# A change to a kernel

A Trainium2 kernel in raw Bass. Each change is traced through the code before it is run; then its result is given, and at the end why.

## The inputs

From the reference program:

~~~python
D_MODEL = 1024
BATCH = 1
SEQ = 512
DEPTH = 2
CHUNK = 64
Q_BLOCK = 128
CONV_K = 4
EPS = 1e-6
GLA_HEADS = 4
GLA_DK = 64
GLA_DV = 128
GLA_QK = GLA_HEADS * GLA_DK
GLA_WIDTH = GLA_HEADS * GLA_DV
GLA_GATE_RANK = 16
GLA_GATE_TEMP = 16.0
DIFF_HEADS = 4
DIFF_DH = 64
DIFF_DV = 2 * DIFF_DH
DIFF_QK = DIFF_HEADS * 2 * DIFF_DH
DIFF_WIDTH = DIFF_HEADS * DIFF_DV
MIX_WIDTH = GLA_WIDTH + DIFF_WIDTH
GLA_CONV_WIDTH = 2 * GLA_QK + GLA_WIDTH
SPLIT_SIZES = (GLA_QK, GLA_QK, GLA_WIDTH, GLA_GATE_RANK, GLA_WIDTH,
               DIFF_QK, DIFF_QK, DIFF_WIDTH, DIFF_WIDTH)
IN_WIDTH = 2 * GLA_QK + 2 * GLA_WIDTH + GLA_GATE_RANK + 2 * DIFF_QK + 2 * DIFF_WIDTH
DEPTH_2 = 1
CHUNK_2 = 128
A_WIDTH = D_MODEL
A_HEADS = 8
A_HEAD_DIM = A_WIDTH // A_HEADS
B_WIDTH = D_MODEL
B_GROUPS = 16
B_GROUP_DIM = B_WIDTH // B_GROUPS
CONV_WIDTH = 3
D_FF = ((8 * D_MODEL // 3 + 127) // 128) * 128
N_IN = 2 * A_WIDTH + 3 * B_WIDTH + 2 * D_MODEL
_drawn_inputs = setup_inputs
def setup_inputs(seed=0):
    out = dict(first_inputs(seed))
    for name, value in second_inputs(seed + 1).items():
        if name != "x":
            out[name + "_2"] = value
    return out
def setup_inputs(seed=0):
    import zlib
    import numpy as np
    out = dict(_drawn_inputs(seed))
    spreads = {}
    factors = {'norm_g': 7.128,
     'w_gk': 3.165,
     'b_gk': 8.0,
     'gla_norm_g': 8.0,
     'qn_g': 8.0,
     'kn_g': 8.0,
     'lam_q1': 5.909,
     'lam_k1': 4.574,
     'lam_q2': 4.798,
     'lam_k2': 6.183,
     'diff_norm_g': 8.0,
     'sgu_norm_2': 200.0,
     'sgu_b_2': 200.0,
     'ffn2_norm_2': 83.912,
     'ffn1_norm_2': 8.0,
     'ffn1_w_in_2': 2.867,
     'ffn1_w_out_2': 2.875,
     'mix_norm_2': 5.925}
    for name, (base, spread) in spreads.items():
        noise = np.random.default_rng([zlib.crc32(name.encode()), seed]).standard_normal(out[name].shape)
        drawn = base * np.exp(spread * noise) if base else spread * noise
        out[name] = __import__('jax').numpy.asarray(drawn.astype(out[name].dtype))
    for name, factor in factors.items():
        out[name] = (out[name] * factor).astype(out[name].dtype)
    return out
~~~

## The kernel

This version passes the check below. Parts that the changes do not touch are left out, as marked.

~~~python
import math
from contextlib import ExitStack
import numpy as np
import concourse.bass as bass
import concourse.mybir as mybir
F32 = mybir.dt.float32
F32R = mybir.dt.float32r
ALU = mybir.AluOpType
ACT = mybir.ActivationFunctionType
AX_X = mybir.AxisListType.X
P = 128
D = 1024
S = 512
KT = D // P
TB = S // P
EPS = 1e-6
LAYERS = 2
CHUNK = 64
NCH = S // CHUNK
HEADS = 4
DK = 64
RANK = 16
CONV_K = 4
GLA_QK = 256
# ... lines 25 to 28 left out
CW = 16 * P
# ... lines 30 to 40 left out
CHUNK0 = {"layer0": 0, "layer1": L_UNITS, "ffn1": 2 * L_UNITS}
CHUNK0["mixer"] = CHUNK0["ffn1"] + FFN_CHUNKS
CHUNK0["ffn2"] = CHUNK0["mixer"] + M_UNITS
STEPS = HEADS * TB
# ... lines 45 to 52 stand in the diff
             for j in range(n) for p in range(4)]
    after = {}
    def put(n, *stage):
        after.setdefault(n, []).append(stage)
# ... lines 57 to 102 left out
def build(nc, ins, out):
    ctx = ExitStack()
    with ctx:
        def sem(name):
            return ctx.enter_context(nc.semaphore(name))
# ... lines 108 to 115 left out
        def sb(name, shape, dt=F32):
# ... lines 117 to 120 left out
        ps = ctx.enter_context(nc.psum_tensor("ps", [P, 8, 512], F32))
        x = sb("x", [P, KT, S])
        xh = sb("xh", [P, KT, S], F32R)
        xl = sb("xl", [P, KT, S], F32R)
        raw = [sb(f"raw{u}", [P, CW]) for u in range(2)]
        wh = [sb(f"wh{u}", [P, CW], F32R) for u in range(2)]
        wl = [sb(f"wl{u}", [P, CW], F32R) for u in range(2)]
        ones = sb("ones", [P, P])
        ident = sb("ident", [P, P])
# ... lines 130 to 133 left out
        sumsq = sb("sumsq", [P, S])
        sq = sb("sq", [P, 2, S])
        tmp = sb("tmp", [P, 2, S])
# ... lines 137 to 139 left out
        mod = sb("mod", [P, LAYERS, 24])
        b_ada = sb("b_ada", [P, LAYERS, 24])
        norm_g = sb("norm_g", [P, LAYERS, KT])
        gains = sb("gains", [P, 4, KT])
        c_col = sb("c_col", [P, KT])
        c_act = sb("c_act", [P, KT])
        conv_w = sb("conv_w", [P, LAYERS, KT, CONV_K])
        conv2_w = sb("conv2_w", [P, KT, 3])
        sgu_g = sb("sgu_g", [P, KT])
        qk_g = sb("qk_g", [P, LAYERS, 2])
        qkg = sb("qkg", [P, LAYERS])
        lam_in = sb("lam_in", [P, LAYERS, 4, DK])
        lam_p = sb("lam_p", [P, LAYERS, 2, DK])
        lam_s = sb("lam_s", [P, LAYERS, 2])
        lam_e = sb("lam_e", [P, LAYERS, 2])
        neglam = sb("neglam", [P, LAYERS])
        o_g = sb("o_g", [P, LAYERS, 2, P])
        wgk = sb("wgk", [RANK + 1, LAYERS, GLA_QK])
        glr = sb("glr", [32, S])
        wr_raw = sb("wr_raw", [P, LAYERS, KT, RANK])
        arena = cursor[0]
        def place(name, shape, dt=F32):
            n = (4 * int(np.prod(shape[1:])) + 31) // 32 * 32
# ... lines 163 to 169 stand in the diff
        u_in = place("u_in", [P, KT, S + CONV_K - 1])
        at_conv = cursor[0]
        conv = place("conv", [P, KT, S])
        q = place("q", [P, HEADS, S])
        k_tok = place("k_tok", [P, TB, WIDTH])
        at_kf = cursor[0]
        kf = place("kf", [P, HEADS, S])
        at_v = cursor[0]
        v = place("v", [P, TB, WIDTH])
        at_zg = cursor[0]
        zg = place("zg", [P, TB, 2 * WIDTH])
        at_p = cursor[0]
        prob = place("prob", [P, 2, 2, S])
        attn_t = place("attn_t", [P, 2, S])
        at_od = cursor[0]
        o_diff = place("o_diff", [P, TB, WIDTH])
        ss_qk = place("ss_qk", [P, 2, TB, 8])
        r_qk = place("r_qk", [P, 2, TB, 8])
        nrq = place("nrq", [P, TB, 8])
        smax = place("smax", [P, 2, 2])
        nbias = place("nbias", [P, 2, 2])
        zs = place("zs", [P, 2, 2])
        rz = place("rz", [P, 2, 2])
        ss_o = place("ss_o", [P, 2, TB, HEADS])
        sd_o = place("sd_o", [P, 2, TB, HEADS])
        r_o = place("r_o", [P, 2, TB, HEADS])
        aend = place("aend", [P, 2, NCH])
# ... lines 197 to 204 left out
        o_gla = at("o_gla", [P, TB, WIDTH], F32, at_conv + 4 * S * 4)
        o = (o_gla, o_diff)
        acc_late = at("acc_late", [P, 4 * D], F32, at_zg)
        ada_late = [at(f"ada_late{n}", [P, D], F32, (at_od, at_od + 4 * D, at_v, at_v + 4 * D)[n])
                    for n in range(4)]
        cursor[0] = arena
        fh = place("fh", [P, FT, S], F32R)
        fl = place("fl", [P, FT, S], F32R)
        gate = place("gate", [P, 2, S])
        cursor[0] = arena
        at_v2 = cursor[0]
        v2 = place("v2", [P, TB, D])
        u2 = place("u2", [P, KT, S])
        bh = at("bh", [P, KT, S], F32R, at_v2)
        bl = at("bl", [P, KT, S], F32R, at_v2 + KT * S * 4)
        ah = place("ah", [P, KT, S], F32R)
        al = place("al", [P, KT, S], F32R)
        at_m = cursor[0]
        cv = place("cv", [P, KT, S])
        mh = at("mh", [P, KT, S], F32R, at_m)
        at_ml = cursor[0]
        ml = place("ml", [P, KT, S], F32R)
        ws_t = at("ws_t", [P, KT, P], F32, at_ml)
        bs = at("bs", [P, KT, P], F32, at_ml + 4096)
        v2_sq = at("v2_sq", [P, D], F32, at_ml + 8192)
        ss_v = at("ss_v", [P, 3, TB], F32, at_ml + 12288)
        gc = place("gc", [P, 2, S])
        tpad = place("tpad", [P, 2, S + 2])
        y = at("y", [P, KT, S], F32, arena)
        raw_landed = [sem(f"raw_landed{u}") for u in range(2)]
# ... lines 235 to 239 left out
        small_in = sem("small_in")
        x_in = sem("x_in")
        c_in = sem("c_in")
        mod_in = sem("mod_in")
        mod_ready = sem("mod_ready")
        xn_ready = sem("xn_ready")
# ... lines 246 to 258 stand in the diff
        lam_exp = sem("lam_exp")
        x_ready = sem("x_ready")
        sq_ready = sem("sq_ready")
# ... lines 262 to 332 left out
        for l in range(LAYERS):
            segments += [(ins[f"layer{l}_stream"], L_UNITS, CW)]
        segments += [(ins["ffn1_in_stream"], FT, CW), (ins["ffn1_out_stream"], 2 * KT, FW),
                     (ins["mixer_stream"], M_UNITS, CW),
                     (ins["ffn2_in_stream"], FT, CW), (ins["ffn2_out_stream"], 2 * KT, FW)]
        CHUNKS = sum(count for _, count, _ in segments)
        small = [
            (gains, ins["gains"]),
            (conv_w, ins["conv_w"]), (conv2_w, ins["conv2_w"]), (sgu_g, ins["sgu_g"]), (qk_g, ins["qk_g"]),
            (wr_raw, ins["w_lr"]),
        ]
        N_SMALL = 16 * (len(small) + 3 + LAYERS)
        @block.sync
        def _(sp):
            sp.dma_start(c_col[:], ins["c_col"]).then_inc(c_in, 16)
# ... lines 348 to 356 stand in the diff
                    sp.dma_start(raw[u][:, 0:size], dram[i * 2 + u]).then_inc(raw_landed[u], 16)
            chunk = 0
            for dram, count, size in segments:
                if chunk == 0:
                    with sp.Fori(0, count // 2 - 1) as i:
                        load_pair(dram[2:], size, i, 2)
                else:
                    with sp.Fori(0, count // 2) as i:
                        load_pair(dram, size, i, chunk)
                chunk += count
            for k in range(KT):
                sp.wait_ge(y_ready, k + 1)
                sp.dma_start(out[:, k], y[:, k]).then_inc(y_out, 16)
            sp.wait_ge(y_out, 16 * KT)
        @block.gpsimd
        def _(pool):
            nc.gpsimd.memset(ones[:], 1.0).then_inc(pool_step, 1)
# ... lines 374 to 380 stand in the diff
                                    pattern=[[-1, P]], channel_multiplier=1).then_inc(pool_step, 1)
            def split(size, i, chunk, u):
                pool.wait_ge(w_high, i * 2 + (chunk + u + 1))
                nc.gpsimd.tensor_tensor(wl[u][:, 0:size], raw[u][:, 0:size], wh[u][:, 0:size].bitcast(F32),
# ... lines 385 to 388 left out
                    for u in range(2):
                        split(size, i, chunk, u)
                chunk += count
# ... lines 392 to 408 stand in the diff
                ins_.then_inc(act_step, 1)
                act.wait_ge(act_step, chain[0])
            def take_high(chunk, i=0):
                if isinstance(i, int) and chunk >= CHUNKS:
                    return
                u = chunk % 2
                act.wait_ge(raw_landed[u], i * 16 + (16 * (chunk // 2) + 16))
# ... lines 416 to 421 stand in the diff
                la, k, col, _ = ADA_LATE_PIECES[n]
                if n >= 4:
                    act.wait_ge(late_used, n - 3)
                act.dma_start(ada_late[n % 4][:], ins["w_ada"][la, k, :, col:col + D]
# ... lines 426 to 436 left out
            def output_squares(n, unit, chunk, count):
                for j in range(count):
# ... lines 439 to 442 left out
                    if j < count - 1:
                        take_high(chunk + j + 2)
                        squares(n, (2 * j + 1,))
            def norm(n, splits=True):
                act.wait_ge(norm_ss, n + 1)
                nc.scalar.activation(norm_sd[:], ps[:, 6, 0:TB], ACT.Sqrt, bias=eps[:, 0:1],
                                     scale=1.0 / D).then_inc(norm_root, 1)
# ... lines 450 to 463 stand in the diff
                take_high(first + 1)
                if splits:
                    for k in range(KT):
                        high(f"norm{n}", k, xh[:, k])
            def high(name, k, dst):
                at_ = SPLIT0[name] + k
                act.wait_ge(tmp_ready, at_ + 1)
# ... lines 471 to 476 stand in the diff
                def empty(stage, j, t):
                    unit = unit0 + PART0[stage] + j
                    u = unit % 2
                    act.wait_ge(tile_done, 2 * unit + t + 1)
                    if t:
                        take_high(unit + 2)
                    bank = ps[:, 2 * u + t]
                    if stage == "conv":
                        dst = u_in[:, 2 * j + t, CONV_K - 1:]
                    elif stage == "q":
                        dst = q[:, 2 * j + t]
                    else:
                        dst = {"k": k_tok, "v": v, "z": zg}[stage][:, 2 * t:2 * t + 2, 256 * j:256 * j + 256]
                        bank = bank.rearrange("p (b c) -> p b c", b=2)
                    nc.scalar.activation(dst, bank, ACT.Copy).then_inc(banks_free[u], 1)
                def mix_highs(j):
                    g, tb = j // TB, j % TB
                    act.wait_ge(o_turned, l * 8 + j + 1)
                    nc.scalar.activation(xh[:, 4 * g:4 * g + 4, tb * P:tb * P + P],
                                         ps[:, 4 + j % 4].rearrange("p (h c) -> p h c", h=4),
                                         ACT.Copy).then_inc(mix_high, 1)
# ... lines 498 to 508 left out
                def copy_turned(s):
# ... lines 510 to 513 left out
                    nc.scalar.activation(attn_t[:, s % 2, 0:n], ps[:, 6, 0:n], ACT.Copy
                                         ).then_inc(at_copied, 1)
                def copy_o(s):
                    qb, h = s // HEADS, s % HEADS
                    act.wait_ge(pv_done, l * STEPS + s + 1)
                    nc.scalar.activation(o_diff[:, qb, h * P:h * P + P], ps[:, 7, 0:P],
                                         ACT.Copy).then_inc(o_copied, 1)
                for stage, *at_ in ORDER:
# ... lines 522 to 524 left out
                    elif stage == "lr":
                        act.wait_ge(glr_done, l + 1)
                        nc.scalar.activation(glr[0:RANK], ps[0:RANK, 4], ACT.Copy).then_inc(glr_copied, 1)
# ... lines 528 to 533 left out
                    elif stage == "conv_act":
                        for m in at_[0]:
                            act.wait_ge(conv_done, l * KT + m + 1)
                            nc.scalar.activation(conv[:, m], conv[:, m], ACT.Silu).then_inc(conv_act, 1)
# ... lines 538 to 550 left out
                    elif stage == "turn_v":
                        tb = at_[0]
                        act.wait_ge(gv_turned, l * TB + tb + 1)
                        nc.scalar.activation(gv[:, tb], ps[:, 4 + tb % 2], ACT.Copy).then_inc(gv_ready, 1)
                    elif stage == "read_out":
                        tb = at_[0]
                        act.wait_ge(gla_o, l * TB + tb + 1)
                        nc.scalar.activation(o_gla[:, tb].rearrange("p (a b c) -> p a b c", a=2, b=2),
                                             ps[:, 6:8, 0:256].rearrange("p b (a c) -> p a b c", a=2),
                                             ACT.Copy).then_inc(gla_copied, 1)
# ... lines 561 to 567 left out
                    elif stage == "turn_keys":
                        for h in range(HEADS):
                            act.wait_ge(k_turned, l * HEADS + h + 1)
                            nc.scalar.activation(kf[:, h], ps[:, 4 + h], ACT.Copy).then_inc(kf_ready, 1)
# ... lines 572 to 582 left out
                    elif stage == "z_act":
# ... lines 584 to 587 left out
                        nc.scalar.activation(part, part, ACT.Silu).then_inc(z_act, 1)
# ... lines 589 to 595 left out
            def ffn(name, n):
# ... lines 597 to 599 left out
                with act.Fori(0, FT // 2) as i:
                    for u in range(2):
                        act.wait_ge(tile_done, i * 4 + (2 * unit + 2 * u + 1))
                        act.wait_ge(tmp_ready, i * 2 + (split + u - 1))
                        nc.scalar.activation(gate[:, u], ps[:, 2 * u], ACT.Silu).then_inc(ff_gate, 1)
# ... lines 605 to 631 left out
            act.dma_start(ws_t[:], ins["sgu_w_t"]).then_inc(sgu_in, 16)
# ... lines 633 to 650 left out
            with act.Fori(0, M_CX // 2) as i:
                for u in range(2):
                    act.wait_ge(tile_done, i * 4 + (2 * unit + 2 * u + 1))
                    act.wait_ge(m_prod, i * 2 + (u + 1))
                    nc.scalar.activation(gc[:, u], ps[:, 2 * u], ACT.Copy).then_inc(m_gc, 1)
# ... lines 656 to 668 left out
            for j in range(KT):
# ... lines 670 to 677 left out
                act.sem_inc(banks_free[0], 2)
# ... lines 679 to 687 left out
        def _(pe):
# ... lines 689 to 697 left out
            def feature_unit(i, unit, chunk, u, moving):
                claim(i, unit, u)
                chunk_ready(i, chunk, u)
                for t in range(2):
                    mh_, ml_ = moving[t]
                    for k in range(KT):
                        cols = slice((t * KT + k) * P, (t * KT + k + 1) * P)
# ... lines 705 to 707 left out
            def token_block(u, tb):
                cols = slice(tb * P, tb * P + P)
                dst = ps[:, 2 * u + tb // 2, (tb % 2) * 256:(tb % 2) * 256 + 256]
# ... lines 711 to 724 left out
            def first_feature_unit(unit, chunk, moving, low0):
                claim(0, unit, 0)
                chunk_ready(0, chunk, 0)
                for k in range(KT):
                    pe.wait_ge(low_ready, low0 + k + 1)
                    for t in range(2):
                        cols = slice((t * KT + k) * P, (t * KT + k + 1) * P)
                        last = products(ps[:, t], (wh[0][:, cols], wl[0][:, cols]),
# ... lines 733 to 735 left out
            def first_token_unit(unit, chunk, low0):
                claim(0, unit, 0)
                chunk_ready(0, chunk, 0)
                for k in range(KT):
                    pe.wait_ge(low_ready, low0 + k + 1)
                    w = slice(k * 256, k * 256 + 256)
                    for tb in range(TB):
                        cols = slice(tb * P, tb * P + P)
                        dst = ps[:, tb // 2, (tb % 2) * 256:(tb % 2) * 256 + 256]
                        nc.tensor.matmul(dst, xh[:, k, cols], wh[0][:, w],
                                         start=(k == 0 and tb % 2 == 0), stop=False)
                        nc.tensor.matmul(dst, xl[:, k, cols], wh[0][:, w], start=False, stop=False)
                        last = nc.tensor.matmul(dst, xh[:, k, cols], wl[0][:, w], start=False,
# ... lines 749 to 752 left out
                with pe.Fori(0, count // 2) as i:
                    for u in range(2):
                        body(i, unit, chunk, u)
# ... lines 756 to 764 stand in the diff
                    nc.tensor.matmul(ps[:, 6, tb:tb + 1], sumsq[:, tb * P:tb * P + P], ones[:, 0:1],
                                     start=(tb == 0), stop=False)
                pe.wait_ge(sq_ready, (n + 1) * KT)
                for tb in range(TB):
                    last = nc.tensor.matmul(ps[:, 6, tb:tb + 1], sq[:, 1, tb * P:tb * P + P], ones[:, 0:1],
                                            start=False, stop=(tb == TB - 1))
                last.then_inc(norm_ss, 1)
            def norm_spread(n):
                pe.wait_ge(diag_ready, n + 1)
                nc.tensor.matmul(ps[:, 7], ones[:], sq[:, 1], start=True,
                                 stop=True).then_inc(norm_bc, 1)
            def norm(n):
                norm_sums(n)
                norm_spread(n)
            pe.wait_ge(consts, N_CONST)
# ... lines 780 to 801 stand in the diff
                    if (stage, j) == ("conv", 0):
                        if p == 0:
                            first_feature_unit(unit0, unit0, (xh, xl), SPLIT0[f"norm{l}"])
# ... lines 805 to 808 left out
                    if stage in ("conv", "q"):
                        for k in range(half * KT // 2, (half + 1) * KT // 2):
                            cols = slice((t * KT + k) * P, (t * KT + k + 1) * P)
                            last = products(ps[:, 2 * u + t], (wh[u][:, cols], wl[u][:, cols]),
# ... lines 813 to 815 left out
                    if half:
                        last.then_inc(tile_done, 1)
                out_unit = unit0 + L_UNITS - L_OUT
                def turn_output(j):
                    g, tb = j // TB, j % TB
                    pe.wait_ge(o_normed, l * 8 + j + 1)
                    for h in range(HEADS):
                        last = nc.tensor.transpose(ps[:, 4 + j % 4, h * P:h * P + P],
                                                   o[g][:, tb, h * P:h * P + P], ident[:])
                    last.then_inc(o_turned, 1)
                def first_out(ks):
                    for u in range(2):
                        for t in range(2):
                            for k in ks:
                                cols = slice((t * KT + k) * P, (t * KT + k + 1) * P)
                                last = products(ps[:, 2 * u + t], (wh[u][:, cols], wl[u][:, cols]),
                                                (xh[:, k], xl[:, k]), k == 0, k == KT - 1)
                            if ks[-1] == KT - 1:
# ... lines 834 to 884 left out
                for stage, *at_ in ORDER:
# ... lines 886 to 912 left out
                    elif stage == "turn_k":
                        pe.wait_ge(conv_act, l * KT + 4)
                        pe.wait_ge(decay_exp, 2 * l + 2)
                        for tb in range(TB):
                            for p in range(2):
                                c0 = (tb % 2) * 256 + p * P
                                last = nc.tensor.transpose(ps[:, 6 + tb // 2, c0:c0 + P],
                                                           conv[:, 2 + p, tb * P:tb * P + P], ident[:])
                        last.then_inc(gk_turned, 1)
                    elif stage == "turn_v":
# ... lines 923 to 927 left out
                        for h in range(HEADS):
                            last = nc.tensor.transpose(ps[:, 4 + tb % 2, h * P:h * P + P],
                                                       conv[:, 4 + h, tb * P:tb * P + P], ident[:])
# ... lines 931 to 938 left out
                    elif stage == "q_sums":
                        pe.wait_ge(q_sq, (l + 1) * HEADS)
                        pe.wait_ge(state_ready, (l + 1) * NCH)
                        for h in range(HEADS):
                            for tb in range(TB):
                                last = nc.tensor.matmul(ps[:, 5, tb * 8 + 2 * h:tb * 8 + 2 * h + 2],
                                                        (sq, tmp)[h // 2][:, h % 2, tb * P:tb * P + P],
                                                        inhalf[:], start=True, stop=True)
                        if l == 0:
                            pe.wait_ge(ada_sum, 3)
                            for m in range(32):
                                last = nc.tensor.matmul(ps[:, 5, 64 + m:65 + m],
                                                        acc_late[:, m * P:m * P + P], ones[:, 0:1],
                                                        start=True, stop=True)
                        last.then_inc(q_ss, 1)
                    elif stage == "turn_keys":
                        pe.wait_ge(k_normed, l + 1)
                        pe.wait_ge(gla_copied, (l + 1) * TB)
                        for h in range(HEADS):
                            for tb in range(TB):
                                last = nc.tensor.transpose(ps[:, 4 + h, tb * P:tb * P + P],
                                                           k_tok[:, tb, h * P:h * P + P], ident[:])
# ... lines 961 to 990 left out
            def ffn(name, n):
# ... lines 992 to 1000 left out
                def output_tile(i, m, low0=None):
                    claim(i, unit, m)
                    for half in range(2):
                        pe.wait_ge(w_ready, i * 4 + (chunk + 2 * m + half + 1))
                        for kk in range(FH):
# ... lines 1006 to 1008 left out
                            cols = slice(kk * P, kk * P + P)
# ... lines 1010 to 1061 left out
        def _(dve):
            chain = [0]
            def link(ins_):
                chain[0] = chain[0] + 1
                ins_.then_inc(dve_step, 1)
                dve.wait_ge(dve_step, chain[0])
            def low(name, k, dst, hi):
                at_ = SPLIT0[name] + k
                dve.wait_ge(high_ready, at_ + 1)
                nc.vector.tensor_tensor(dst, tmp[:, k % 2], hi.bitcast(F32), ALU.subtract).then_inc(low_ready, 1)
# ... lines 1072 to 1075 left out
            def add_square(n, m):
# ... lines 1077 to 1084 left out
                if m == KT - 2:
                    dve.wait_ge(sq_used, at_ + 1)
                    dve.sem_inc(sumsq_ready, 1)
            def norm_head(n):
                dve.wait_ge(norm_root, n + 1)
                dve.sem_inc(sq_used, 1)
# ... lines 1091 to 1094 left out
            def norm(n, gain, shift=None):
# ... lines 1096 to 1098 left out
                for k in range(KT):
# ... lines 1100 to 1106 left out
                    if shift is None:
                        nc.vector.scalar_tensor_tensor(out=tmp[:, k % 2], in0=x[:, k],
                                                       scalar=gain[:, k:k + 1], in1=ps[:, 7],
                                                       op0=ALU.mult, op1=ALU.mult).then_inc(tmp_ready, 1)
                    else:
                        link(nc.vector.tensor_tensor(tmp[:, k % 2], x[:, k], ps[:, 7], ALU.mult))
                        nc.vector.tensor_scalar(tmp[:, k % 2], tmp[:, k % 2], gain[:, k:k + 1],
                                                shift[:, k:k + 1], ALU.mult, ALU.add).then_inc(tmp_ready, 1)
# ... lines 1115 to 1118 left out
            def residual(n, unit, scale_of, whole_unit):
                for m in range(KT):
# ... lines 1121 to 1125 left out
                    nc.vector.scalar_tensor_tensor(out=x[:, m], in0=ps[:, 2 * u + t], scalar=scale_of(m),
                                                   in1=x[:, m], op0=ALU.mult, op1=ALU.add
                                                   ).then_inc(x_ready, 1)
                    dve.wait_ge(x_ready, (n - 1) * KT + m + 1)
                    dve.sem_inc(banks_free[u], 2 if whole_unit else 1)
            for u in range(2):
                dve.sem_inc(banks_free[u], 2)
# ... lines 1133 to 1135 left out
            for h in range(2):
                rows = slice(h * 64, h * 64 + 64)
                nc.vector.memset(inchunk[rows, h:h + 1], 1.0 / 16).then_inc(consts, 1)
# ... lines 1139 to 1145 stand in the diff
                if before is None:
                    ins_ = nc.vector.tensor_scalar(dst, w, c_act[:, k:k + 1], None, ALU.mult)
                else:
                    dve.wait_ge(used, before)
# ... lines 1150 to 1168 stand in the diff
            def rank_zeros():
                link(nc.vector.memset(wr_h[:].bitcast(F32), 0.0))
                link(nc.vector.memset(wr_l[:].bitcast(F32), 0.0))
            def rank_weights(l):
                link(nc.vector.tensor_copy(wr_h[:, :, 0:RANK], wr_raw[:, l]))
                nc.vector.tensor_tensor(wr_l[:, :, 0:RANK], wr_raw[:, l], wr_h[:, :, 0:RANK].bitcast(F32),
# ... lines 1175 to 1177 left out
            def spread_x(ks):
                for k in ks:
                    nc.vector.tensor_tensor(xn[:, k], x[:, k], ps[:, 7], ALU.mult).then_inc(xn_ready, 1)
            def first_low(k):
                dve.wait_ge(high_ready, k + 1)
                nc.vector.tensor_tensor(xl[:, k], tmp[:, k % 2], xh[:, k].bitcast(F32), ALU.subtract
                                        ).then_inc(low_ready, 1)
# ... lines 1185 to 1200 stand in the diff
                if k >= 2:
                    dve.wait_ge(low_ready, k - 1)
                nc.vector.tensor_scalar(tmp[:, k % 2], xn[:, k], mod[:, 0, 8 + k:9 + k], mod[:, 0, k:k + 1],
                                        ALU.mult, ALU.add).then_inc(tmp_ready, 1)
# ... lines 1205 to 1210 left out
            dve.wait_ge(small_in, N_SMALL)
            nc.vector.tensor_tensor(qkg[:], qk_g[:, :, 0], qk_g[:, :, 1], ALU.mult).then_inc(dve_step, 1)
            nc.vector.tensor_tensor(lam_p[:], lam_in[:, :, 0:4:2], lam_in[:, :, 1:4:2], ALU.mult
# ... lines 1214 to 1218 left out
            link(nc.vector.tensor_scalar(qkg[:], qkg[:], DK ** -0.5, None, ALU.mult))
            nc.vector.tensor_reduce(lam_s[:], lam_p[:], AX_X, ALU.add).then_inc(lam_ready, 1)
            for l in range(LAYERS):
                link(nc.vector.tensor_scalar(o_g[:, l, 1], o_g[:, l, 1], 1.0 - lam_init(l), None, ALU.mult))
            for l in range(LAYERS):
                unit0 = UNIT0[f"layer{l}"]
                if l:
                    norm(l, mod[:, l, 8:16], mod[:, l, 0:8])
                if l == 0:
                    dve.wait_ge(lam_exp, 1)
                    for ll in range(LAYERS):
                        link(nc.vector.scalar_tensor_tensor(out=neglam[:, ll:ll + 1], in0=lam_e[:, ll, 1:2],
                                                            scalar=-lam_init(ll), in1=lam_e[:, ll, 0:1],
                                                            op0=ALU.add, op1=ALU.subtract))
# ... lines 1233 to 1262 left out
                def combine(s):
# ... lines 1264 to 1268 left out
                    nc.vector.scalar_tensor_tensor(out=prob[:, s % 2, 0, 0:n], in0=prob[:, s % 2, 0, 0:n],
                                                   scalar=rz[:, s % 2, 0:1], in1=prob[:, s % 2, 1, 0:n],
                                                   op0=ALU.mult, op1=ALU.add).then_inc(attn_ready, 1)
# ... lines 1272 to 1278 left out
                for stage, *at_ in ORDER:
                    if stage == "ada":
                        if l == 0:
# ... lines 1282 to 1286 left out
                            if n == ADA_LATE - 1:
                                dve.wait_ge(late_used, ADA_LATE)
                                dve.sem_inc(ada_sum, 1)
# ... lines 1290 to 1312 left out
                    elif stage == "outer":
# ... lines 1314 to 1317 left out
                        for p in range(2):
                            if c == 0:
                                ins_ = nc.vector.tensor_copy(states[:, 0, p], ps[:, 4, p * 256:p * 256 + 256])
                            else:
                                ins_ = nc.vector.scalar_tensor_tensor(
                                    out=states[:, c, p], in0=states[:, c - 1, p], scalar=aend[:, p, c:c + 1],
                                    in1=ps[:, 4 + c % 2, p * 256:p * 256 + 256], op0=ALU.mult, op1=ALU.add)
# ... lines 1325 to 1327 left out
                    elif stage == "gla_ss":
                        dve.wait_ge(gla_copied, l * TB + at_[0] + 1)
                        head_sums(0, at_[0])
                        if at_[0] == TB - 1:
                            dve.sem_inc(o_var, 1)
                    elif stage == "q_squares":
                        for h in range(HEADS):
                            copied("q", h // 2, h % 2)
                            nc.vector.tensor_tensor((sq, tmp)[h // 2][:, h % 2], q[:, h], q[:, h], ALU.mult
# ... lines 1337 to 1339 left out
                    elif stage == "k_sums":
# ... lines 1341 to 1343 left out
                        link(nc.vector.tensor_reduce(ss_qk[:, 0].rearrange("p b g -> p (b g)"),
                                                     k_sq[:].rearrange("p b (g d) -> p (b g) d", d=DK),
                                                     AX_X, ALU.add))
                    elif stage == "qk_norm":
                        dve.wait_ge(q_ss, l + 1)
# ... lines 1349 to 1356 stand in the diff
                        keys = k_tok[:].rearrange("p b (g d) -> p (b g) d", d=DK)
                        rk = r_qk[:, 0].rearrange("p b g -> p (b g)").unsqueeze(2)
                        nc.vector.tensor_tensor(keys, keys, rk.to_broadcast([P, TB * 8, DK]), ALU.mult
# ... lines 1360 to 1372 left out
                    elif stage == "gated":
                        g, tb = at_
                        if g == 1 and tb == 0:
                            dve.sem_inc(o_var, 1)
# ... lines 1377 to 1384 left out
                if l + 1 < LAYERS:
# ... lines 1386 to 1388 left out
                residual(l + 1, unit0 + L_UNITS - L_OUT, lambda m: mod[:, l, 16 + m:17 + m], False)
            def ffn(name, n, gain):
# ... lines 1391 to 1393 left out
                with dve.Fori(0, FT // 2) as i:
                    for u in range(2):
# ... lines 1396 to 1401 left out
                        dve.sem_inc(banks_free[u], 2)
# ... lines 1403 to 1413 left out
            dve.sem_inc(m_prod, 2)
# ... lines 1415 to 1419 left out
            dve.sem_inc(m_root_in, 1)
# ... lines 1421 to 1424 left out
            dve.sem_inc(m_vn, 1)
            unit += M_V + M_U
            for j in range(M_CX):
# ... lines 1428 to 1431 left out
                dve.sem_inc(banks_free[u], 2)
                dve.sem_inc(m_prod, 1)
# ... lines 1434 to 1440 left out
            for h in range(KT):
# ... lines 1442 to 1447 left out
                dve.sem_inc(sgu_free, 1)
                nc.vector.tensor_tensor(tmp[:, h % 2], tmp[:, h % 2], u2[:, h], ALU.mult).then_inc(tmp_ready, 1)
# ... lines 1450 to 1452 left out
            for m in range(KT):
# ... lines 1454 to 1459 left out
                dve.sem_inc(banks_free[u], 1)
                low("gb", m, bl[:, m], bh[:, m])
            unit += M_GB
            for j in range(KT):
# ... lines 1464 to 1468 left out
                dve.sem_inc(banks_free[1], 2)
                nc.vector.tensor_tensor(tmp[:, j % 2], gc[:, 0], gc[:, 1], ALU.add).then_inc(tmp_ready, 1)
                dve.wait_ge(tmp_ready, SPLIT0["merge"] + j + 1)
                dve.sem_inc(m_sig_used, 2)
# ... lines 1473 to 1496 left out
def kernel(x, c, w_ada, b_ada, norm_g, w_in, conv_w, w_gk, b_gk, gla_norm_g, qn_g, kn_g, lam_q1, lam_k1,
# ... lines 1498 to 1520 left out
    at, cols = 0, {}
    for name, n in (("gq", 256), ("gk", 256), ("gv", 512), ("lr", RANK), ("gz", 512), ("dq", 512),
                    ("dk", 512), ("dv", 512), ("dz", 512)):
        cols[name] = slice(at, at + n)
# ... lines 1525 to 1542 left out
    ins = {name: nc.dram_tensor(name, a.shape, F32, kind="ExternalInput").ap() for name, a in arrays.items()}
# ... lines 1544 to 1547 left out
~~~

## The check

Each version is built for the chip and then run in the instruction-level simulator with its race detector on. The run must end, and the outputs must be finite and agree with the reference within bounds. A version can fail by a data race, a semaphore race, a deadlock, NaN or inf, wrong values, a read of memory that it has not written, or a refusal by the build. The simulator fills memory that was never written with NaN and refuses most reads of bytes that still belong to an earlier tile. The race detector takes semaphore waits and drains, with what follows from them, as order. Queue order serves between TensorE's matmuls and transposes, except in the row-tile case below; on another engine it does not order a compute instruction's write after an earlier compute instruction's read, whatever the distance. It also counts as data races, when nothing orders them, two engines on one PSUM bank and 32-partition quadrant, reads included; two matmuls from different row tiles of one tiling mode into one bank and quadrant; and two Pool instructions in which different Q7 cores both read or both write the same 16 partitions, the cores being counted from each operand's start partition. A wait on an engine's compute instruction covers its earlier compute instructions. Most reads of SBUF or PSUM bytes last written under another tensor's name are refused, padding included.

## Change 1, to the kernel above

~~~diff
--- before.py
+++ after.py
@@ -45,8 +45,7 @@
 ADA_LATE_PIECES = [(0, k, 2 * D, 0) for k in range(KT)] + \
                   [(1, k, part * D, (1 + part) * D) for k in range(KT) for part in range(3)]
 ADA_LATE = len(ADA_LATE_PIECES)
-ADA_PE = (0, 1, 3, 5)
-ADA_DVE = (2, 4, 6, 7)
+ADA_COLS = 4
 def layer_order():
     parts = [("part", stage, j, p) for stage, n in
              (("conv", L_CONV), ("q", L_Q), ("k", L_K), ("v", L_V), ("z", L_Z))
@@ -163,7 +162,7 @@
             t = at(name, shape, dt, cursor[0])
             cursor[0] += n
             return t
-        acc = place("ada_acc", [P, 2 * D])
+        c_wide = place("c_wide", [P, KT, 32])
         ada_w = [place(f"ada_w{k}", [P, 2 * D]) for k in range(KT)]
         xn = place("xn", [P, KT, S])
         cursor[0] = arena
@@ -246,13 +245,14 @@
         ada_landed = [sem(f"ada_landed{k}") for k in range(KT)]
         late_landed = [sem(f"late_landed{n}") for n in range(4)]
         late_used = sem("late_used")
-        ada_used = sem("ada_used")
         consts = sem("consts")
         dve_step = sem("dve_step")
         act_step = sem("act_step")
         pool_step = sem("pool_step")
         c_ready = sem("c_ready")
         ada_sum = sem("ada_sum")
+        ada_rows = sem("ada_rows")
+        rows_copied = sem("rows_copied")
         ada_cols = sem("ada_cols")
         ada_read = sem("ada_read")
         lam_ready = sem("lam_ready")
@@ -348,9 +348,9 @@
             sp.dma_start(x[:], ins["x_t"]).then_inc(x_in, 16)
             for k in range(KT):
                 sp.dma_start(ada_w[k][:], ins["w_ada"][0, k, :, 0:2 * D]).then_inc(ada_landed[k], 16)
-                if k == 1:
-                    sp.dma_start(raw[0][:], ins["layer0_stream"][0]).then_inc(raw_landed[0], 16)
-            sp.dma_start(raw[1][:], ins["layer0_stream"][1]).then_inc(raw_landed[1], 16)
+                if k in (0, 5):
+                    u = k // 5
+                    sp.dma_start(raw[u][:], ins["layer0_stream"][u]).then_inc(raw_landed[u], 16)
             def load_pair(dram, size, i, chunk):
                 for u in range(2):
                     sp.wait_ge(w_ready, i * 2 + (chunk + u - 1))
@@ -374,7 +374,8 @@
             nc.gpsimd.memset(ident[:], 0.0).then_inc(pool_step, 1)
             nc.gpsimd.memset(later[:], 1.0 / 16).then_inc(pool_step, 1)
             nc.gpsimd.memset(glr[:], 1.0).then_inc(pool_step, 1)
-            pool.wait_ge(pool_step, 4)
+            nc.gpsimd.memset(c_wide[:], 0.0).then_inc(pool_step, 1)
+            pool.wait_ge(pool_step, 5)
             nc.gpsimd.affine_select(out=ident[:], in_=ident[:], compare_op=ALU.not_equal, fill=1.0, base=0,
                                     pattern=[[-1, P]], channel_multiplier=1).then_inc(pool_step, 1)
             nc.gpsimd.affine_select(out=later[:], in_=later[:], compare_op=ALU.is_gt, fill=0.0, base=0,
@@ -392,17 +393,18 @@
         N_CONST = 10
         @block.scalar
         def _(act):
-            act.dma_start(b_ada[:], ins["b_ada"]).then_inc(mod_in, 16)
-            act.dma_start(norm_g[:], ins["norm_g"]).then_inc(mod_in, 16)
-            for dst, src in small:
-                act.dma_start(dst[:], src).then_inc(small_in, 16)
-            act.dma_start(lam_in[:], ins["lam"].to_broadcast([P, LAYERS * 4 * DK])
-                          .rearrange("p (l a d) -> p l a d", l=LAYERS, a=4)).then_inc(small_in, 16)
-            act.dma_start(o_g[:], ins["o_g"].to_broadcast([P, LAYERS * 2 * P])
-                          .rearrange("p (l a d) -> p l a d", l=LAYERS, a=2)).then_inc(small_in, 16)
-            act.dma_start(wgk[0:RANK], ins["w_gk"]).then_inc(small_in, 16)
-            for l in range(LAYERS):
-                act.dma_start(wgk[RANK:RANK + 1, l], ins["b_gk"][l:l + 1]).then_inc(small_in, 16)
+            def small_loads():
+                act.dma_start(b_ada[:], ins["b_ada"]).then_inc(mod_in, 16)
+                act.dma_start(norm_g[:], ins["norm_g"]).then_inc(mod_in, 16)
+                for dst, src in small:
+                    act.dma_start(dst[:], src).then_inc(small_in, 16)
+                act.dma_start(lam_in[:], ins["lam"].to_broadcast([P, LAYERS * 4 * DK])
+                              .rearrange("p (l a d) -> p l a d", l=LAYERS, a=4)).then_inc(small_in, 16)
+                act.dma_start(o_g[:], ins["o_g"].to_broadcast([P, LAYERS * 2 * P])
+                              .rearrange("p (l a d) -> p l a d", l=LAYERS, a=2)).then_inc(small_in, 16)
+                act.dma_start(wgk[0:RANK], ins["w_gk"]).then_inc(small_in, 16)
+                for l in range(LAYERS):
+                    act.dma_start(wgk[RANK:RANK + 1, l], ins["b_gk"][l:l + 1]).then_inc(small_in, 16)
             chain = [0]
             def link(ins_):
                 chain[0] += 1
@@ -416,6 +418,8 @@
                 nc.scalar.activation(wh[u][:], raw[u][:], ACT.Copy).then_inc(w_high, 1)
             act.wait_ge(c_in, 16)
             nc.scalar.activation(c_act[:], c_col[:], ACT.Silu).then_inc(c_ready, 1)
+            act.wait_ge(pool_step, 5)
+            nc.scalar.activation(c_wide[:, :, 0], c_col[:], ACT.Silu).then_inc(c_ready, 1)
             def late_load(n):
                 if n >= ADA_LATE:
                     return
@@ -450,14 +454,14 @@
                 first = (0, CHUNK0["layer1"], CHUNK0["ffn1"], CHUNK0["mixer"], CHUNK0["ffn2"], CHUNKS)[n]
                 if n == 0:
                     take_high(first)
+                    take_high(first + 1)
+                    act.wait_ge(ada_rows, 1)
+                    nc.scalar.activation(tmp[:, 0], ps[:, 4], ACT.Copy).then_inc(rows_copied, 1)
+                    act.wait_ge(mod_ready, 1)
                     for k in range(KT):
                         act.wait_ge(xn_ready, k + 1)
-                        if k == 0:
-                            act.wait_ge(mod_ready, 1)
                         nc.scalar.activation(xh[:, k], xn[:, k], ACT.Identity, bias=mod[:, 0, k:k + 1],
                                              scale=mod[:, 0, 8 + k:9 + k]).then_inc(high_ready, 1)
-                        if k == 1:
-                            take_high(first + 1)
                     act.wait_ge(lam_ready, 1)
                     nc.scalar.activation(lam_e[:], lam_s[:], ACT.Exp).then_inc(lam_exp, 1)
                     return
@@ -471,6 +475,7 @@
                 nc.scalar.activation(dst, tmp[:, k % 2], ACT.Copy).then_inc(high_ready, 1)
             act.wait_ge(consts, N_CONST)
             squares(0)
+            small_loads()
             for l in range(LAYERS):
                 unit0 = UNIT0[f"layer{l}"]
                 norm(l)
@@ -756,9 +761,11 @@
             both_x = [(xh, xl), (xh, xl)]
             def ada_tile(k):
                 pe.wait_ge(ada_landed[k], 16)
-                for m in range(16):
-                    nc.tensor.matmul(ps[:, 4, m:m + 1], ada_w[k][:, m * P:m * P + P], c_act[:, k:k + 1],
-                                     start=(k == ADA_PE[0] and m == 0), stop=False)
+                for b in range(ADA_COLS):
+                    last = nc.tensor.matmul(ps[32 * b:32 * b + 32, 4], c_wide[:, k], ada_w[k][:, b * S:b * S + S],
+                                            start=(k == 0), stop=(k == KT - 1))
+                if k == KT - 1:
+                    last.then_inc(ada_rows, 1)
             def norm_sums(n):
                 pe.wait_ge(sumsq_ready, n + 1)
                 for tb in range(TB):
@@ -780,22 +787,19 @@
             for l in range(LAYERS):
                 unit0 = UNIT0[f"layer{l}"]
                 if l == 0:
-                    pe.wait_ge(c_ready, 1)
-                    ada_tile(ADA_PE[0])
-                    ada_tile(ADA_PE[1])
+                    pe.wait_ge(c_ready, 2)
+                    ada_tile(0)
                     norm_sums(0)
-                    ada_tile(ADA_PE[2])
+                    ada_tile(1)
                     norm_spread(0)
-                    ada_tile(ADA_PE[3])
+                    for k in range(2, KT):
+                        ada_tile(k)
+                    pe.wait_ge(rows_copied, 1)
+                    for i in range(TB):
+                        last = nc.tensor.transpose(ps[:, 5, i * P:i * P + P], tmp[:, 0, i * P:i * P + P], ident[:])
+                    last.then_inc(ada_cols, 1)
                 else:
                     norm(l)
-                if l == 0:
-                    for half in range(2):
-                        pe.wait_ge(ada_sum, half + 1)
-                        for m in range(8 * half, 8 * half + 8):
-                            last = nc.tensor.matmul(ps[:, 4, m:m + 1], acc[:, m * P:m * P + P], ones[:, 0:1],
-                                                    start=False, stop=(m == 15))
-                    last.then_inc(ada_cols, 1)
                 def part(stage, j, p):
                     unit = unit0 + PART0[stage] + j
                     u, t, half = unit % 2, p // 2, p % 2
@@ -1139,7 +1143,7 @@
                 nc.vector.memset(inhalf[rows, h:h + 1], 1.0).then_inc(consts, 1)
             for i, value in enumerate((EPS, 64 * EPS, 1.0)):
                 nc.vector.memset(eps[:, i:i + 1], value).then_inc(consts, 1)
-            dve.wait_ge(pool_step, 6)
+            dve.wait_ge(pool_step, 7)
             nc.vector.memset(later[64:128, 0:64], 0.0).then_inc(consts, 1)
             dve.wait_ge(consts, N_CONST)
             def ada_piece(dst, w, k, used, before):
@@ -1150,19 +1154,10 @@
                     ins_ = nc.vector.scalar_tensor_tensor(out=dst, in0=w, scalar=c_act[:, k:k + 1],
                                                           in1=dst, op0=ALU.mult, op1=ALU.add)
                 ins_.then_inc(used, 1)
-            def ada_first(ks):
-                for k in ks:
-                    dve.wait_ge(ada_landed[k], 16)
-                    for half in range(2):
-                        cols = slice(half * D, half * D + D)
-                        done = 2 * ADA_DVE.index(k) + half
-                        ada_piece(acc[:, cols], ada_w[k][:, cols], k, ada_used,
-                                  None if k == ADA_DVE[0] else done - 1)
-                        if k == ADA_DVE[-1]:
-                            dve.wait_ge(ada_used, done + 1)
-                            dve.sem_inc(ada_sum, 1)
             def modulation(l, mod_part, sums):
-                link(nc.vector.tensor_tensor(mod[:, l, mod_part], sums, b_ada[:, l, mod_part], ALU.add))
+                shape = dict(b=4) if l == 0 and mod_part.start == 0 else dict(b=1)
+                link(nc.vector.tensor_tensor(mod[:, l, mod_part].rearrange("p (b i) -> p b i", **shape), sums,
+                                             b_ada[:, l, mod_part].rearrange("p (b i) -> p b i", **shape), ALU.add))
                 if mod_part.start == 0:
                     link(nc.vector.scalar_tensor_tensor(out=mod[:, l, 8:16], in0=mod[:, l, 8:16], scalar=1.0,
                                                         in1=norm_g[:, l], op0=ALU.add, op1=ALU.mult))
@@ -1185,16 +1180,12 @@
             dve.wait_ge(c_ready, 1)
             for m in range(KT - 1):
                 add_square(0, m)
-            ada_first((2,))
             norm_head(0)
-            ada_first((4,))
             dve.wait_ge(norm_bc, 1)
-            spread_x(range(0, 4))
-            ada_first((6, 7))
-            spread_x(range(4, KT))
+            spread_x(range(KT))
             dve.wait_ge(mod_in, 32)
             dve.wait_ge(ada_cols, 1)
-            modulation(0, slice(0, 16), ps[:, 4, 0:16])
+            modulation(0, slice(0, 16), ps[:, 5].rearrange("p (i b r) -> p b i r", i=4, b=4)[:, :, :, 0])
             dve.sem_inc(mod_ready, 1)
             dve.wait_ge(xn_ready, KT)
             for k in range(KT):
@@ -1349,8 +1340,8 @@
                         nc.vector.tensor_copy(ss_qk[:, 1].rearrange("p b g -> p (b g)"), ps[:, 5, 0:32]
                                               ).then_inc(qk_var, 1)
                         if l == 0:
-                            modulation(0, slice(16, 24), ps[:, 5, 64:72])
-                            modulation(1, slice(0, 24), ps[:, 5, 72:96])
+                            modulation(0, slice(16, 24), ps[:, 5, 64:72].unsqueeze(1))
+                            modulation(1, slice(0, 24), ps[:, 5, 72:96].unsqueeze(1))
                         dve.wait_ge(qk_root, l + 1)
                         link(nc.vector.reciprocal(r_qk[:], r_qk[:]))
                         link(nc.vector.tensor_scalar(nrq[:], r_qk[:, 1], -1.0, None, ALU.mult))
~~~

### Trace

1. The diff, in order.
 - `ADA_PE`/`ADA_DVE` become `ADA_COLS = 4`.
 - `acc` (8192 bytes a partition) becomes `c_wide` [P, 8, 32] (1024 bytes), so `ada_w` and `xn` move down 7168 bytes.
 - Semaphore `ada_used` goes; `ada_rows` and `rows_copied` arrive.
 - SP loads `raw[0]` after tile 0 and `raw[1]` after tile 5.
 - Pool adds a memset of `c_wide`; its wait becomes 5.
 - ACT moves the small loads behind `squares(0)`, fills `c_wide[:, :, 0]`, and copies bank 4 to `tmp[:, 0]`.
 - PE runs all eight tiles into four quadrants of bank 4, then transposes into bank 5. Its `ada_sum` waits for halves 1 and 2 go.
 - DVE waits for `pool_step` 7, loses `ada_first`, and reads bank 5 through a new view. `modulation` gets 3-D shapes.

2. Pool count. The five memsets (ones, ident, later, glr, c_wide) give 5, and both `affine_select`s are issued only after `pool.wait_ge(pool_step, 5)`. The total is 7, as DVE waits. ACT's `act.wait_ge(pool_step, 5)` can be met only by all five memsets, so its column write into `c_wide` follows the zeros. `c_ready` reaches 1 with `c_act` and 2 with `c_wide`, both from ACT. DVE waits for 1 and PE for 2, each for what it needs.

3. Placement, as offsets from `arena`. `c_wide` is 0 to 1024, `ada_w[k]` starts at 1024 + 8192k, the last ends at 66560, and `xn` is 66560 to 82944. In the layer map `v` starts at 57440, `zg` at 65632 and `o_diff` at 94304. Can a late load at `at_v` overwrite `ada_w[6]` (50176 to 58368) or `ada_w[7]` while PE reads them? The calls of `late_load` are left out. The old map also had `ada_w[6]` under `at_v` (57344 to 65536). Any load issued after ACT's `norm(0)` follows `act.wait_ge(ada_rows, 1)`, which the last matmul of tile 7 raises. `acc_late` lies over `xn`. DVE writes it after its lows, and those wait for `high_ready`, so ACT's reads of `xn` are done. No conflict shows in the printed lines.

4. Tile matmuls. `c_wide[:, k]` is [128, 32], the moving operand is [128, 512], and the output is [32, 512] at partitions 32b in bank 4. The four instructions are different column tiles of the full row span, and the Trainium skill's PSUM page gives one bank in different quadrants to different column tiles. It also clears bits per bank and quadrant, so `start=(k == 0)` on each b does not harm its neighbours. For k = 0 each quadrant overwrites; for k = 3 it adds; k = 7, b = 3 raises `ada_rows`. Column 0 holds silu(c) and the rest are zeros, so row 32b holds the sum for columns 512b to 512b+511. The operands are legal, with a width of 512 fp32 in one bank.

5. Copy and transpose. All 128 partitions of bank 4 are written, so the copy reads no unwritten bytes. `tmp[:, 0]` is next written by DVE's `tensor_scalar` for k = 0, after `dve.wait_ge(ada_cols, 1)`, and PE's read ended by then. Transpose i puts at `ps[p, 5, 128i + 32b + r]` the value of row 32b + r, column 128i + p. The view `"p (i b r) -> p b i r"` at r = 0 yields index 4b + i, which stands for column 512b + 128i + p = 128(4b + i) + p. For b = 1, i = 2 this is m = 6, and `mod` split as (b i) puts it at 6. The values and the shape [P, 4, 4] agree.

6. Banks after that. Bank 4's next PE writer comes after `rows_copied`. Bank 5's comes after first units that wait on `low_ready`, which DVE raises after reading bank 5. The late calls pass [P, 1, 8] and [P, 1, 24] against b = 1, so those shapes match too.

7. Start-up waits. ACT's `squares(0)` needs `x_in` and DVE's adds, neither of which needs the small loads. DVE asks for `mod_in` 32 and `small_in` only after the adds and `norm_head`. PE goes tile 0, `norm_sums`, tile 1, `norm_spread`, tiles 2 to 7; ACT copies; PE transposes; DVE forms `mod` and raises `mod_ready`; ACT makes the highs. There is no cycle. `take_high(1)` earlier needs only `raw_landed[1]`, which SP supplies without waiting on anyone.

8. The waits that belonged to the removed block. `ada_first` held `dve.sem_inc(ada_sum, 1)` under `if k == ADA_DVE[-1]`, executed for both halves of k = 7, so `ada_sum` was 2 after start-up. The PE block that waited for `half + 1`, values 1 and 2, went with it. Who else uses `ada_sum`? DVE's "ada" stage, at l == 0 and `n == ADA_LATE - 1`, does `dve.wait_ge(late_used, ADA_LATE)` and `dve.sem_inc(ada_sum, 1)`. That was the third increment. PE's "q_sums" stage at l == 0 has `pe.wait_ge(ada_sum, 3)`.

9. Does the diff renumber that wait? Its PE hunks end with the start-up part of layer 0, and the next hunk is DVE's constants. The "q_sums" lines are in no hunk, so the wait stays at 3. The old total of 2 + 1 = 3 met it exactly. The new total is 1, since n reaches `ADA_LATE - 1` = 31 once and only in layer 0.

10. Consequence. PE stops in layer 0's "q_sums" with `ada_sum` at 1 at most. `q_ss` is never raised, so DVE stops at `dve.wait_ge(q_ss, l + 1)` in "qk_norm". `turn_keys` and the output unit behind it on PE never run, `y_ready` never rises, and SP waits for ever. This holds on every schedule.

11. Weighing. The new data path through banks 4 and 5 traces as right and ordered. Its least certain point is the fp32 output at partition 96, which the skill permits as a column tile. The certain fault is the stale threshold 3 against a single remaining increment. The forecast is a hang in the first layer, before any output is stored.

Verdict before the run: it deadlocks (chance of passing: 3 in 100).

### Result

The version deadlocked.

~~~text
DeadlockException: Deadlock detected!
simulate(): machine quiescent with 47 timeline(s) still parked — deadlock:
  core 0 I-2773: parked on SemWait { wait: SyncWait { sync_type: semaphore, id: 132, ant_name: Some("ada_sum"), wait_mode: sem_ge_imm, wait_value: Some(3), wait_reg: None }, receive_overhead_ns: 29 }
  core 0 I-398: parked on SemWait { wait: SyncWait { sync_type: semaphore, id: 102, ant_name: Some("w_high"), wait_mode: sem_ge_reg, wait_value: None, wait_reg: Some("Pool_tmp_395") }, receive_overhead_ns: 35 }
  core 0 I-731: parked on SemWait { wait: SyncWait { sync_type: semaphore, id: 157, ant_name: Some("qk_var"), wait_mode: sem_ge_imm, wait_value: Some(1), wait_reg: None }, receive_overhead_ns: 8 }
[cut]
~~~

## Trying a fix

Steps 8 to 10 of the trace found this fault. The message's first line is its PE wait: `ada_sum` is parked at `wait_value: Some(3)`, while the only increment left is the one in DVE's "ada" stage. The `w_high` and `qk_var` waits are likely its followers; the list is cut.

~~~diff
--- before.py
+++ after.py
@@ -950,5 +950,5 @@
                                                         inhalf[:], start=True, stop=True)
                         if l == 0:
-                            pe.wait_ge(ada_sum, 3)
+                            pe.wait_ge(ada_sum, 1)
                             for m in range(32):
                                 last = nc.tensor.matmul(ps[:, 5, 64 + m:65 + m],
~~~

The single `dve.sem_inc(ada_sum, 1)` follows `dve.wait_ge(late_used, ADA_LATE)`, so a threshold of 1 still orders the 32 column sums after every write of `acc_late`. The count is now met exactly. The remaining risk is a second fault that the hang hid: a late load over `ada_w`, a first touch of bank 4 or 5 by left-out lines, or a race in `tmp`. The start-up path had already run past its waits, which weighs in favour. Chance of passing: 82 in 100.

The patched version passed the check.

The run confirms that the threshold was the fault and that no second one lay behind it in the simulator; the patched version was not run on a chip. The patch cures the fault: PE still waits for DVE's late increment, and no overlap or part of the change is given up. That every write of `acc_late` comes earlier rests partly on left-out calls of `ada_piece`. By the same count, leaving the wait at 3 and making the late increment `dve.sem_inc(ada_sum, 3)` would also serve; this was not run.

## Why change 1 failed

The rule is arithmetic from the code: a wait cannot be met above the total of the increments. Before the change, the two increments of `ada_first` made up the difference. A chip would hang too, and the Trainium skill's "Debugging Trainium Hangs" lists unsatisfiable semaphore waits as a cause. The failing version was not run on a chip.

The trace in hindsight. Steps 8 and 9 decided it, and they hold. Step 3 relied on left-out `late_load` calls, on an unprinted `WIDTH` and on DVE's left-out writes of `acc_late`; step 6 relied on left-out users of banks 4 and 5. The patched version, which differs from the failing one in that wait alone, passed, and this supports the new bank 4 and bank 5 path in the simulator, the [32, 512] outputs at partition 96 included; on a chip this is not run.

To carry over. When a change deletes a block that increments a semaphore, total the increments that remain and compare them with every wait on that semaphore, also far-off ones that the diff does not show.
